# A stack of feed-forward, RWKV and mLSTM layers with final normalization

A Trainium2 kernel in Tile, and a series of changes to it. Each change is traced through the code, then its result is given.

The kernel keeps eight feature tiles `self.x` in SBUF and runs feed-forward, RWKV and mLSTM stages over them, with the tokens cut into two parts by `PARTS`. Dense products split weights and activations into high and low F32R halves, and `mm3` adds three matmuls into one PSUM bank for each block. In the RWKV stage, `rwkv_slots` interleaves dense units with generators that carry the recurrence chunk by chunk, and these share banks tagged `ps`, `pq`, `pd`, `pc` and `b`. VectorE, ScalarE and GpSimd evacuate or transform the results, and DMAs bring in weights and states. Tile derives the semaphores from tile accesses and slot releases, and manual NoSync edges add a chosen issue order on PE.

## The inputs

The reference program's inputs, by name, type and shape:

~~~text
x_prompt: float32 [1, 512, 1024]
x_sample: float32 [8, 4, 1024]
state_rwkv_S: float32 [1, 8, 16, 64, 64]
state_rwkv_shift: float32 [1, 8, 1024]
state_mlstm_C: float32 [1, 8, 8, 128, 64]
state_mlstm_n: float32 [1, 8, 8, 64]
state_mlstm_m: float32 [1, 8, 8]
state_mlstm_conv: float32 [1, 8, 3, 1024]
norm_ffa: float32 [2, 1024]
ffa_wg: float32 [2, 1024, 2816]
ffa_wu: float32 [2, 1024, 2816]
ffa_wd: float32 [2, 2816, 1024]
norm_mix: float32 [2, 1024]
norm_ffb: float32 [2, 1024]
ffb_wg: float32 [2, 1024, 2816]
ffb_wu: float32 [2, 1024, 2816]
ffb_wd: float32 [2, 2816, 1024]
rw_mu: float32 [1, 6, 1024]
rw_wr: float32 [1, 1024, 1024]
rw_wk: float32 [1, 1024, 1024]
rw_wv: float32 [1, 1024, 1024]
rw_wo: float32 [1, 1024, 1024]
rw_w0: float32 [1, 1024]
rw_w1: float32 [1, 1024, 64]
rw_w2: float32 [1, 64, 1024]
rw_a0: float32 [1, 1024]
rw_a1: float32 [1, 1024, 64]
rw_a2: float32 [1, 64, 1024]
rw_g1: float32 [1, 1024, 160]
rw_g2: float32 [1, 160, 1024]
rw_k_k: float32 [1, 1024]
rw_k_a: float32 [1, 1024]
rw_r_k: float32 [1, 16, 64]
rw_gn_w: float32 [1, 1024]
rw_gn_b: float32 [1, 1024]
ml_w_in: float32 [1, 1024, 3088]
ml_b_if: float32 [1, 16]
ml_conv_w: float32 [1, 4, 1024]
ml_conv_b: float32 [1, 1024]
ml_norm_w: float32 [1, 1024]
ml_w_out: float32 [1, 1024, 1024]
norm_final: float32 [1024]
~~~

## The kernel

This version passes the check below. Parts that the changes do not touch are left out, as marked.

~~~python
import math
from contextlib import ExitStack, contextmanager
import numpy as np
import concourse.bass as bass
import concourse.tile as tile
from concourse import mybir
F32 = mybir.dt.float32
F32R = mybir.dt.float32r
F16 = mybir.dt.float16
AF = mybir.ActivationFunctionType
ALU = mybir.AluOpType
PSUM = bass.MemoryType.PSUM
DRAM = bass.MemoryType.DRAM
P = 128
D = 1024
KT = 8
FT = 22
TP = 512
NB = 8
NS = 4
TS = NB * NS
TT = TP + TS
HA = TP // 2
HB = TT - HA
OFF = 20000
SPS = 4
NMX = 19
NT1 = 3
NOG = 5
NX = 4
WW = 512
NW = 4
FILL = {0: 4, 1: 4, 2: 1, 3: 4, 5: 3, 14: 3}
FILL2 = {5: 3, 6: 3, 9: 4}
PARTS = (slice(0, HA), slice(HA, TT))
NPAIR = 8
ND = NPAIR // 2
NA2 = 10
CH = 64
NCH = TP // CH
MLC = 128
NMLC = TP // MLC
EPS = 1e-6
GN_EPS = 64e-5
DECAY = math.exp(-0.5)
NEG = -1.0e30
VEC = {}
# ... lines 48 to 53 left out
NVEC = _nv
def blocks(w, mw):
    kd, md = w.shape
    kt, mt = -(-kd // P), -(-md // mw)
    out = np.zeros((mt, P, kt, mw), w.dtype)
    full = np.zeros((kt * P, mt * mw), w.dtype)
    full[:kd, :md] = w
    out[...] = full.reshape(kt, P, mt, mw).transpose(2, 1, 0, 3)
    return out.reshape(mt, P, kt * mw)
def feat(v):
    return np.asarray(v).reshape(-1, P).T
# ... lines 65 to 117 left out
CONSTS = const_arrays()
C_ALL = ("ident", "ones")
C_RW = ("bones", "cen", "maskg", "masks", "bds", "seqm")
C_RW2 = ("emask",)
C_ML = ("cmask", "csmask", "qmask", "seqm")
def pack(names):
    cols, at, parts = {}, 0, []
    for n in names:
        a = CONSTS[n]
        cols[n] = (at, at + a.shape[1])
        at += a.shape[1]
        parts.append(a)
    return cols, np.ascontiguousarray(np.concatenate(parts, 1))
PACKS = {"c_all": pack(C_ALL), "c_rw": pack(C_RW), "c_rw2": pack(C_RW2), "c_ml": pack(C_ML),
         "c_scan": pack(("scanm",)), "c_mscan": pack(("mscan",)), "c_lsel": pack(("lsel",))}
def lay_out(inp):
# ... lines 134 to 162 left out
    v = np.zeros((P, NVEC), np.float32)
    def put(n, arr):
        v[:, VEC[n]:VEC[n] + arr.shape[1]] = arr
    for i in range(2):
        put(f"nfa{i}", feat(inp["norm_ffa"][i]))
        put(f"nm{i}", feat(inp["norm_mix"][i]))
        put(f"nfb{i}", feat(inp["norm_ffb"][i]))
    put("nfin", feat(inp["norm_final"]))
    put("mu", feat(inp["rw_mu"][0]))
    for n, s in (("w0", "rw_w0"), ("a0", "rw_a0"), ("kk", "rw_k_k"), ("ka", "rw_k_a"), ("rk", "rw_r_k"),
                 ("gnw", "rw_gn_w"), ("gnb", "rw_gn_b")):
        put(n, feat(inp[s][0]))
    put("cw", feat(inp["ml_conv_w"][0]))
    put("cb", feat(inp["ml_conv_b"][0]))
    put("mnw", feat(inp["ml_norm_w"][0]))
    bif = inp["ml_b_if"][0]
    v[0:8, VEC["bif"]] = bif[:8]
# ... lines 180 to 192 left out
OUT = {"yT": (KT, P, TT), "o_shift": (P, KT * 9), "pS": (NPAIR, P, 64), "sS": (NPAIR, P, NB * 64),
# ... lines 194 to 211 left out
    def __init__(self, d, by):
        self.d, self.by = d, by
    def __getitem__(self, k):
        return self.d[k + self.by]
class Unit:
    def __init__(self, *parts):
        self.parts = parts
    def __call__(self):
        for _, f in self.parts:
            f()
class Plain:
    def __init__(self, t, engine):
        self.t, self.engine = t, engine
    def matmul(self, *a, **k):
        return self.put(self.engine.matmul, a, k)
    def transpose(self, *a, **k):
        return self.put(self.engine.transpose, a, k)
    def put(self, f, a, k):
        with self.t.tc.high_priority(-self.t.off):
            return self.t.ordered(f(*a, **k))
class Trunk:
    def __init__(self, tc, nc, a, o, pool):
        self.tc, self.nc, self.a, self.o, self.pool = tc, nc, a, o, pool
        self.n = 0
        self.last = None
        self.hn = {}
        self.V, self.S, self.G, self.T = nc.vector, nc.scalar, nc.gpsimd, nc.tensor
        self.off, self.PT = 0, Plain(self, nc.tensor)
        self.order, self.in_order = None, False
        self.gens = {}
    def tile(self, tag, bufs, shape, dt=F32):
        self.n += 1
        return self.pool.tile(shape, dt, tag=tag, name=f"{tag}_{self.n}", bufs=bufs)
    def local(self, tag, bufs, shape, dt=F32):
        self.n += 1
        return self.lp.tile(shape, dt, tag=tag, name=f"{tag}_{self.n}", bufs=bufs)
    def unit(self, tag, bufs, dt=F32):
        return self.local(tag, bufs, [P, TT], dt)
    def a2(self, dt=F32):
        return self.tile("a2", NA2, [P, 2, TT], dt)
    def t1(self, w=HB):
        return self.tile("t1", NT1, [P, HB])[:, :w]
    def bank(self, tag, bufs, dt=F32):
        self.n += 1
        return self.psum.tile([P, 512], dt, tag=tag, name=f"{tag}_{self.n}", bufs=bufs)
    def ps(self):
        return self.bank("ps", self.nps)
    def sm(self):
        return self.bank("sm", 6)
    @contextmanager
    def scope(self, name, nps=8):
        old = (getattr(self, "lp", None), getattr(self, "psum", None), getattr(self, "nps", None))
        with self.tc.tile_pool(name=name, bufs=1) as self.lp:
            if nps:
                self.nps = nps
                with self.tc.tile_pool(name=name + "_ps", bufs=1, space=PSUM) as self.psum:
                    yield
            else:
                yield
        self.lp, self.psum, self.nps = old
    def vec(self, name, k, rows=slice(0, P)):
        c = VEC[name] + k
        return self.vecs[rows, c:c + 1]
    def load(self, name):
        a = self.a[name]
        t = self.tile("c_" + name, 1, list(a.shape))
        self.nc.sync.dma_start(t, a)
        return t
    def load_pack(self, name, make):
        a = self.a[name]
        t = make("c_" + name, 1, list(a.shape))
        self.nc.sync.dma_start(t, a)
        for n, (b, e) in PACKS[name][0].items():
            setattr(self, n, t[:, b:e])
    def setup(self):
        self.vecs = self.load("vecs")
        self.early = self.tile("wr", 3, [P, 1024])
        self.nc.sync.dma_start(self.early[:, :WW], self.a["f0a_g"][0][:, :WW])
        self.x = [self.tile("x", 8, [P, TT]) for _ in range(KT)]
# ... lines 291 to 294 left out
        cs = self.tile("epsc", 1, [P, 4])
# ... lines 296 to 298 left out
    def load_x(self, i, ks=range(KT)):
        for k in ks:
            self.nc.sync.dma_start(self.x[k][:, PARTS[i]], self.a["xT"][k][:, PARTS[i]])
    def weight(self, ap):
        w = ap.shape[-1]
        raw, self.early = self.early, None
        if raw is None:
            raw = self.tile("wr", 3, [P, 1024])
            self.nc.sync.dma_start(raw[:, :w], ap)
        parts = []
        for c in range(0, w, WW):
            n = min(WW, w - c)
            parts.append([self.tile(t, NW, [P, WW], F32R)[:, :n] for t in ("wh", "wl")])
            self.split(*parts[-1], raw[:, c:c + n])
        def part(c):
            q, b = divmod(c.start, WW)
            return [t[:, b:b + c.stop - c.start] for t in parts[q]]
        return part
    def split(self, dst_h, dst_l, src):
        self.S.copy(dst_h, src)
        self.V.tensor_tensor(dst_l, src, dst_h, op=ALU.subtract)
    def mm3(self, out, wh, wl, xh, xl, start, stop):
        T = self.PT if self.off else self.T
        first = T.matmul(out, wh, xh, start=start, stop=False)
        T.matmul(out, wh, xl, start=False, stop=False)
        last = T.matmul(out, wl, xh, start=False, stop=stop)
        if not self.off and self.in_order:
            if self.order is not None:
                self.after(first, self.order)
            self.order = last
    def dense(self, ap, xs, evac, mw=P):
        wt = self.weight(ap)
        for i, hs in enumerate(PARTS):
            ps = self.ps()[:mw, :hs.stop - hs.start]
            for k in range(KT):
                c = slice(k * mw, (k + 1) * mw)
                self.mm3(ps, *wt(c), xs[k][0][:, hs], xs[k][1][:, hs], k == 0, k == KT - 1)
            evac(i, hs, ps)
    def squares(self, k, hs, acc):
        sq = acc if k == 0 else self.t1(hs.stop - hs.start)
        self.S.activation(sq, self.x[k][:, hs], AF.Square)
        if k:
            self.V.tensor_tensor(acc, acc, sq, op=ALU.add)
    def factor(self, ps, rs, keep=False):
        if keep:
            self.act(rs, ps, AF.Ln, scale=1.0 / D, bias=self.eps)
            self.act(rs, rs, AF.Exp, scale=-0.5)
        else:
            self.last = self.S.activation(rs, ps, AF.Sqrt, scale=1.0 / D, bias=self.eps)
            self.V.reciprocal(rs, rs)
    def norm_factor(self, rs, ps, keep=False):
        ps = ps[:, :rs.shape[-1]]
        self.T.matmul(ps, self.ones, rs, start=True, stop=True)
        self.factor(ps, rs, keep)
    def norm_split(self, g, parts=PARTS):
        ts = [self.a2(F32R) for _ in range(KT)]
        rs = [self.tile("rms", 2, [P, HB])[:, :hs.stop - hs.start] for hs in parts]
        for hs in parts:
            self.split_scaled(g, hs, [(t[:, 0, hs], t[:, 1, hs]) for t in ts])
        for i, hs in enumerate(parts):
            for k in range(KT):
                self.squares(k, hs, rs[i])
        return [(t[:, 0, :], t[:, 1, :]) for t in ts], rs
    def split_scaled(self, g, hs, dst):
        for k, (hi, lo) in enumerate(dst):
            gv = self.vec(g, k)
            self.S.activation(hi, self.x[k][:, hs], AF.Identity, scale=gv)
            self.V.scalar_tensor_tensor(lo, self.x[k][:, hs], gv, hi.bitcast(F32), op0=ALU.mult, op1=ALU.subtract)
    def ffn(self, name, g, parts=PARTS):
# ... lines 368 to 370 left out
        parts = [(hs, slice(hs.start - lo_, hs.stop - lo_), hs.stop - hs.start) for hs in parts]
        for m in range(FT):
            wg = self.weight(self.a[name + "_g"][m])
            wu = self.weight(self.a[name + "_u"][m])
            hh, hl = [self.local("h", 44, [P, TT], F32R)[:, :hi_ - lo_] for _ in range(2)]
            for i, (hs, ds, w_) in enumerate(parts):
                pg, pu = self.ps(), self.ps()
                for ps, wt in ((pg, wg), (pu, wu)):
                    for k in range(KT):
                        c = slice(k * P, (k + 1) * P)
                        self.mm3(ps[:, :w_], *wt(c), xs[k][0][:, hs], xs[k][1][:, hs], k == 0, k == KT - 1)
                if m == 0:
                    self.norm_factor(rs[i], self.ps())
                s, w = self.t1(w_), self.t1(w_)
                self.V.tensor_tensor(s, pg[:, :w_], rs[i], op=ALU.mult)
                self.V.tensor_tensor(w, pu[:, :w_], rs[i], op=ALU.mult)
                self.last = self.S.activation(s, s, AF.Silu)
                self.G.tensor_tensor(s, s, w, op=ALU.mult)
                self.split(hh[:, ds], hl[:, ds], s)
            hs_.append((hh, hl))
            if m == 1 and name == "f0a":
                self.load_x(1)
        kb = (0, 8, 16, FT)
        for m in range(KT):
            pss = [self.ps() for _ in parts]
            def rows(b):
                return self.weight(self.a[name + "_d"][m][:, kb[b] * P:kb[b + 1] * P])
            def part(b, i, w):
                hs, ds, w_ = parts[i]
                for k in range(kb[b], kb[b + 1]):
                    c = slice((k - kb[b]) * P, (k - kb[b] + 1) * P)
                    self.mm3(pss[i][:, :w_], *w(c), hs_[k][0][:, ds], hs_[k][1][:, ds], k == 0, k == FT - 1)
                if b == 2:
                    self.V.scalar_tensor_tensor(self.x[m][:, hs], pss[i][:, :w_], 0.5, self.x[m][:, hs], op0=ALU.mult, op1=ALU.add)
            if m < KT - 1:
                for b in range(3):
                    w = rows(b)
                    for i in range(len(parts)):
                        part(b, i, w)
            else:
                ws = [rows(b) for b in range(3)]
                for i in range(len(parts)):
                    for b in range(3):
                        part(b, i, ws[b])
    def hm(self, w, tag="hm"):
        return self.local(tag, self.nhm[tag], [P, HB], F32R)[:, :w]
    def ffn_units(self, name, g, i, groups=(0, 8, 15, FT)):
        V, S, G = self.V, self.S, self.G
        hs = PARTS[i]
        w_ = hs.stop - hs.start
        xs = []
        rs = self.tile("rms", 2, [P, HB])[:, :w_]
        h = {}
        def start():
            for k in range(KT):
                early = i == 0 and k < NX
                xs.append([self.local("xs", 2 * NX, [P, HA], F32R) if early else self.rk(i, F32R) for _ in range(2)])
            self.split_scaled(g, hs, xs)
            for k in range(KT):
                self.squares(k, hs, rs)
            self.norm_factor(rs, self.bank("pd", 2), True)
        def up(m):
            ps = []
            def half(n):
                ps.append(self.bank("pd", 2)[:, :w_])
                self.part_dense(self.weight(self.a[name + n][m]), ps[-1], xs)
            def second():
                half("_u")
                s, w, e = self.t1(w_), self.t1(w_), self.t1(w_)
                V.tensor_tensor(s, ps[0], rs, op=ALU.mult)
                V.tensor_tensor(w, ps[1], rs, op=ALU.mult)
                self.sigmoid(e, s)
                G.tensor_tensor(s, s, w, op=ALU.mult)
                G.tensor_tensor(s, s, e, op=ALU.mult)
                h[m] = [self.hm(w_) for _ in range(2)]
                self.split(*h[m], s)
            return Unit((24, lambda: half("_g")), (24, second))
        def down(m, k0, k1):
            wt = self.weight(self.a[name + "_d"][m][:, k0 * P:k1 * P])
            ps = self.bank("pd", 2)
            self.part_dense(wt, ps[:, :w_], [h[k] for k in range(k0, k1)])
            V.scalar_tensor_tensor(self.x[m][:, hs], ps[:, :w_], 0.5, self.x[m][:, hs], op0=ALU.mult, op1=ALU.add)
        us = [start]
        for k0, k1 in zip(groups, groups[1:]):
            us += [up(m) for m in range(k0, k1)]
            us += [Unit((3 * (k1 - k0), lambda m=m, k0=k0, k1=k1: down(m, k0, k1))) for m in range(KT)]
        return us
    def dense_units(self, ap, xs, evac):
        wt = []
        def unit(i, hs):
            if not wt:
                wt.append(self.weight(ap))
            ps = self.ps()[:, :hs.stop - hs.start]
            n = ap.shape[-1] // P
            for k in range(n):
                x = xs[k]
                self.mm3(ps, *wt[0](slice(k * P, (k + 1) * P)), x[0][:, hs], x[1][:, hs], k == 0, k == n - 1)
            evac(i, hs, ps)
        return [lambda i=i, hs=hs: unit(i, hs) for i, hs in enumerate(PARTS)]
    def project_units(self, name, ys, half):
        units = []
        for m in range(KT):
            def evac(i, hs, ps, m=m):
                self.V.tensor_tensor(self.x[m][:, hs], ps, self.x[m][:, hs], op=ALU.add)
            ks = slice(half * 4 * P, (half + 1) * 4 * P)
            units += self.dense_units(self.a[name][m][:, ks], Shift(ys, half * 4), evac)
        return units
    def final(self):
        rs = [self.tile("rms", 2, [P, HB])[:, :hs.stop - hs.start] for hs in PARTS]
        with self.tc.high_priority(2000):
            for k in range(KT):
                for i, hs in enumerate(PARTS):
                    self.squares(k, hs, rs[i])
            for i, hs in enumerate(PARTS):
                self.norm_factor(rs[i], self.ps())
                w = hs.stop - hs.start
                per = 2 * TT // w
                for k0 in range(0, KT, per):
                    ks = range(k0, min(KT, k0 + per))
                    y = self.a2().rearrange("p a b -> p (a b)")[:, :len(ks) * w].rearrange("p (k t) -> p k t", k=len(ks))
                    for k in ks:
                        t, x, g = y[:, k - k0], self.x[k][:, hs], self.vec("nfin", k)
                        if k % 3 == 0:
                            self.S.activation(t, x, AF.Copy, scale=g)
                            self.G.tensor_tensor(t, t, rs[i], op=ALU.mult)
                        else:
                            self.V.scalar_tensor_tensor(t, x, g, rs[i], op0=ALU.mult, op1=ALU.mult)
                    self.nc.sync.dma_start(self.o["yT"][k0:ks.stop].rearrange("k p t -> p k t")[:, :, hs], y)
    def rwkv(self, before=None, after=None):
        with self.scope("rw", nps=1):
# ... lines 501 to 504 left out
            with self.tc.tile_pool(name="spill", bufs=1, space=DRAM) as dp:
                self.saved = [dp.tile([P, TT], F32, tag=f"xs{k}", name=f"xs{k}", bufs=1) for k in range(KT)]
                self.r, self.k, self.y = [[{}, {}] for _ in range(3)]
                self.v = [[t[:, hs] for t in self.x] for hs in PARTS]
                self.d, self.quad, self.st, self.xt, self.uv = [{} for _ in range(5)]
                self.chain, self.chain_y = [self.bank("pc", 2) for _ in range(2)]
                self.nhm = {"mx": NMX, "hm": 8}
                with self.scope("rw1", nps=0):
# ... lines 513 to 544 left out
    def step(self, n=1):
        for f in self.todo[:n]:
            f()
        del self.todo[:n]
    def in_pool(self, pool, tag, bufs, shape, dt=F32):
        self.n += 1
        return pool.tile(shape, dt, tag=tag, name=f"{tag}_{self.n}", bufs=bufs)
    @staticmethod
    def by_seq(t):
        return t.rearrange("p (b t) -> p b t", t=NS)
    @staticmethod
    def by_chunk(t):
        return t[:, :HA].rearrange("p (c t) -> p c t", t=CH)
    def rwkv_setup(self):
        nc, V, S = self.nc, self.V, self.S
        em = self.tile("wr", 3, [P, 1024])[:, :448]
# ... lines 561 to 578 left out
    def rk(self, i, dt=F32):
        return self.rp(f"rk{i}", 17, [P, PARTS[i].stop - PARTS[i].start], dt)
    def rwkv_norm(self, i):
# ... lines 582 to 585 left out
        rs = self.tile("rms", 2, [P, HB])[:, :hs.stop - hs.start]
        for k in range(KT):
            self.squares(k, hs, rs)
        self.norm_factor(rs, self.bank("pd", 2), True)
        for k in range(KT):
            V.scalar_tensor_tensor(self.x[k][:, hs], self.x[k][:, hs], self.vec("nm0", k), rs, op0=ALU.mult, op1=ALU.mult)
# ... lines 592 to 602 left out
        else:
            t = self.rp("gm", 2, [P, 2048])
            self.dx = [t[:, k * HA:(k + 1) * HA] for k in range(KT)]
        sub = lambda *t: self.G.tensor_tensor(*t, op=ALU.subtract)
# ... lines 607 to 616 left out
    def rwkv_mix(self, c, i):
        V, S = self.V, self.S
        r = []
        for k, d in enumerate(self.dx):
            xn = self.x[k][:, PARTS[i]]
            h, l = [self.hm(xn.shape[-1], "mx") for _ in range(2)]
            m = self.local("m", 3, [P, HB])[:, :xn.shape[-1]]
            V.scalar_tensor_tensor(m, d, self.vec("mu", c * 8 + k), xn, op0=ALU.mult, op1=ALU.add)
            S.copy(h, m)
            (self.G if k % 2 else V).tensor_tensor(l, m, h.bitcast(F32), op=ALU.subtract)
            r.append((h, l))
        return r
    def ordered(self, r):
        if self.in_order:
            if self.order is not None:
                self.after(r, self.order)
            self.order = r
        return r
    def part_dense(self, w, ps, xs, mw=P):
        for k in range(len(xs)):
            c = slice(k * mw, (k + 1) * mw)
            self.mm3(ps, *w(c), xs[k][0], xs[k][1], k == 0, k == len(xs) - 1)
    def rwkv_project(self, n, c, i):
        hs = PARTS[i]
        xs = []
        def unit(m):
            ps = self.bank("pd", 2)[:, :hs.stop - hs.start]
            self.part_dense(self.weight(self.a["r_w" + n][m]), ps, xs)
            if n == "v":
                t = self.v[i][m]
            else:
                t = getattr(self, n)[i][m] = self.rk(i)
            self.S.copy(t, ps)
        return [Unit((0, lambda: xs.extend(self.rwkv_mix(c, i))))] + [lambda m=m: unit(m) for m in range(KT)]
    def rwkv_low_rank(self, i):
        S = self.S
# ... lines 653 to 655 left out
        def mix(c):
            xs[c] = self.rwkv_mix(c, i)
        def unit(n, c, mw, rows, dst):
            ps = self.bank("pd", 2)[:mw, :w]
            self.part_dense(self.weight(self.a[n][0]), ps, xs[c], mw)
            t = self.t1(HB)[rows, :w]
            if c == 1:
# ... lines 663 to 671 left out
            else:
                self.sigmoid(t, ps[rows])
            if dst is None:
                hi = self.hm(w, "mx")
                S.copy(hi[:96], t)
# ... lines 677 to 687 left out
    def rwkv_first(self, i):
        low, k = self.rwkv_low_rank(i), self.rwkv_project("k", 2, i)
        return ([Unit((0, lambda: self.rwkv_norm(i)))] + low[:4] + self.rwkv_project("r", 0, i) + k[:5],
                k[5:] + low[4:] + self.rwkv_project("v", 3, i))
    def keep_table(self):
        self.pre = self.S.preload_act_table_set("natural_log_exp_and_others")
        if self.last is not None:
            self.after(self.pre, self.last)
    def sigmoid(self, out, in_):
        self.act(out, in_, AF.Exp, scale=-1.0)
        self.G.tensor_scalar(out, out, 1e18, None, op0=ALU.min)
        self.act(out, out, AF.Ln, bias=self.one[:out.shape[0]])
        self.act(out, out, AF.Exp, scale=-1.0)
    def after(self, later, earlier):
        self.tc.add_manual_dep(later.ins if hasattr(later, "ins") else later,
                               (earlier.ins if hasattr(earlier, "ins") else earlier).name,
                               mybir.DependencyInfo(mybir.DependencyClass.NoSync, mybir.DependencyReason.DATA),
                               reason="order")
    def act(self, out, in_, func, **kw):
        r = self.S.activation(out, in_, func, **kw)
        if func in (AF.Exp, AF.Ln):
            self.after(r, self.pre)
        return r
    def rwkv_ahead(self, m):
        if m < 2 * ND:
            self.d[m] = []
            for a in range(2):
                yield from self.rwkv_prep(2 * (m % ND) + a, m // ND, self.d[m])
    def rwkv_square(self, m):
        if m < 2 * ND:
            yield from self.rwkv_quad(m, self.d[m])
    def rwkv_value(self, m):
        if m < 2 * ND:
            uv = self.rp("uv", 2, [P, 1024]).rearrange("p (a c h v) -> p a c h v", a=2, c=4, h=2)
            for a in range(2):
                yield from self.rwkv_tokens(2 * (m % ND) + a, m // ND, self.d[m][a]["v"], uv[:, a])
            self.uv[m] = uv
    def rwkv_samples(self, m):
        i, j = divmod(m, ND)
        for a in range(2):
            yield from self.rwkv_sample(2 * j + a, self.d[m][a])
    def rwkv_finishes(self, m):
        i, j = divmod(m, ND)
        for a in range(2):
            yield from self.rwkv_finish(2 * j + a, i, m)
    def begin(self, name, gen):
        self.gens[name] = [gen, next(gen, None)]
    def advance(self, name):
        g = self.gens[name]
        g[1] = next(g[0], None)
        if g[1] is None:
            del self.gens[name]
    def drain(self, *names):
        for name in names:
            while name in self.gens:
                self.advance(name)
    def rwkv_phase(self, places):
        with self.tc.high_priority(OFF):
            self.off = OFF
            seen = set()
            for name in list(self.gens):
                place = self.gens[name][1]
                if place in places and (place == "s" or place not in seen):
                    seen.add(place)
                    self.advance(name)
            self.off = 0
    def rwkv_slots(self, t0, t1):
        todo = [p for u in self.todo for p in (u.parts if isinstance(u, Unit) else ((24, u),))]
        self.todo = []
        total, left, n = sum(c for c, _ in todo), 0, 2 * SPS * (t1 - t0)
        done, k = 0, 0
        self.in_order = True
        def dense():
            nonlocal done, k
            k += 1
            while todo and done + todo[0][0] / 2 <= total * k / n:
                c, f = todo.pop(0)
                done += c
                f()
        for t in range(t0, t1):
            m, c = divmod(t, 4)
            i, j = divmod(m, ND)
            with self.tc.high_priority(OFF):
                self.off = OFF
                if c == 0:
                    self.drain("quad", "px", "value", "ahead", "sample")
                    if m + 1 < 2 * ND:
                        self.begin("px", self.rwkv_rows(m + 1))
                        self.begin("quad", self.rwkv_square(m + 1))
                        if m + 1 != ND:
                            self.begin("value", self.rwkv_value(m + 1))
                    if i:
                        self.begin("sample", self.rwkv_samples(m))
                if c == 2:
                    self.begin("ahead", self.rwkv_ahead(m + 2))
                self.begin("chunk", self.rwkv_chunk(m, c))
                self.off = 0
            for q in range(SPS):
                self.rwkv_phase(("s",))
                dense()
                self.rwkv_phase(("pq", "ps"))
                dense()
            with self.tc.high_priority(OFF):
                self.off = OFF
                self.drain("chunk")
                if c == 3:
                    self.drain("finish", "sample")
                    self.begin("finish", self.rwkv_finishes(m))
                if t == 4 * ND or t == 8 * ND - 1:
                    self.drain("finish")
                self.off = 0
        while todo:
            todo.pop(0)[1]()
        self.in_order = False
    def all_of(self, gen):
        for _ in gen:
            pass
    def rwkv_out(self, i):
        hs = PARTS[i]
        w = hs.stop - hs.start
        ys = [self.y[i][k] for k in range(KT)]
        def unit(m):
            self.nc.sync.dma_start(self.x[m][:, hs], self.saved[m][:, hs])
            ps = self.bank("pd", 2)[:, :w]
            self.part_dense(self.weight(self.a["r_wo"][m]), ps, ys)
            self.V.tensor_tensor(self.x[m][:, hs], ps, self.x[m][:, hs], op=ALU.add)
        return [lambda m=m: unit(m) for m in range(KT)]
    def low_rank(self, tag, ap):
        w = ap.shape[-1]
        raw = self.raw[:, :w]
        hi, lo = [self.rp(tag + t, 1, [P, w], F32R) for t in "hl"]
        self.nc.sync.dma_start(raw, ap)
        self.split(hi, lo, raw)
        return hi, lo
    def rwkv_prep(self, j, i, out_):
        nc, V, S, G, T = self.nc, self.V, self.S, self.G, self.PT
        R = (slice(0, 64), slice(64, 128))
# ... lines 825 to 832 left out
        for e, rows in enumerate(R):
            yield "s"
            ps = self.bank("pq", 1)[:, :w]
            self.mm3(ps, wa2[0][rows], wa2[1][rows], hwa[rows, 0, hs], hwa[rows, 1, hs], True, True)
            self.act(swa[:, e], ps, AF.Exp, scale=-1.0, bias=der[:, 8 + e * 8 + j:9 + e * 8 + j])
        V.tensor_scalar(swa, swa, 1e18, None, op0=ALU.min)
# ... lines 839 to 847 left out
        S.activation(q, k, AF.Square, scale=self.vec("kk", j))
        yield "pq"
        ps = self.bank("pq", 1)[:, :w]
        T.matmul(ps, self.bones, q, start=True, stop=True)
        V.tensor_scalar(q, ps, 1e-24, None, op0=ALU.max)
# ... lines 853 to 880 left out
    def rwkv_quad(self, m, ds):
        V, S, G, T = self.V, self.S, self.G, self.PT
        R = (slice(0, 64), slice(64, 128))
        W = 8 * CH
# ... lines 885 to 891 left out
        def each(f):
            for q in range(8):
                for g in range(2):
                    f(R[g], slice(q * CH, (q + 1) * CH), slice(W + q * CH, W + (q + 1) * CH))
# ... lines 896 to 913 left out
        def part(l):
            e = self.rp("e", 2, [P, W], F16)
            G.tensor_tensor(q8(e), q8(nh), wide(em(l)), op=ALU.mult)
            return e
# ... lines 918 to 943 left out
        def residual(r, a, b):
            T.matmul(pr[r, a], id16[r], id16[r], start=True, stop=False)
            T.matmul(pr[r, a], nl[r, a], ti[r, a], start=False, stop=False)
            T.matmul(pr[r, a], nh[r, a], ti[r, a], start=False, stop=True)
# ... lines 948 to 957 left out
    def rwkv_rows(self, m):
        self.xt[m] = xt = self.rp("xt", 2, [P, 1024])
        for a, d in enumerate(self.d[m]):
            yield "pq"
            px = self.bank("pq", 1)
            for i in range(4):
                self.PT.transpose(px[:, i * P:(i + 1) * P], d["xc"][:, i].rearrange("p x t -> p (x t)"), self.ident)
            self.S.copy(xt[:, a * 512:(a + 1) * 512], px)
    def wide_bank(self):
        self.n += 1
        return self.psum.tile([P, 1024], F32, tag="b", name=f"b_{self.n}", bufs=1)
    def rwkv_tokens(self, j, i, v, uv):
        V, S, T = self.V, self.S, self.PT
        R = (slice(0, 64), slice(64, 128))
# ... lines 972 to 985 left out
    def rwkv_chunk(self, m, c):
        V, S, T = self.V, self.S, self.PT
        R = (slice(0, 64), slice(64, 128))
        gm, tf, xt = self.quad[m]
        uv = self.uv[m]
        ds = self.d[m]
        st = self.st.get((m - ND) if c == 0 else m)
        arc, pc = [d["arc"] for d in ds], [d["pc"][:, c:c + 1] for d in ds]
        col = lambda a: slice(a * 64, (a + 1) * 64)
        reg = lambda z: self.chain[:, z * P:(z + 1) * P]
        pairs = [(a, h) for a in range(2) for h in range(2)]
        if st is not None:
            sp = self.rp("sp", 1, [P, P])
            for a in range(2):
                S.activation(sp[:, col(a)], st[:, col(a)], AF.Copy, scale=pc[a])
        pr, pu, pn = reg(c % 2), reg(2), reg(3)
        yield "s"
        for a in range(2):
            for h in range(2):
                T.matmul(pr[R[1 - h], col(a)], gm[R[h], a, c, 1 - h, 0:64], uv[R[h], a, c, h, :], start=True, stop=st is None)
            for h in range(2 if st is not None else 0):
                T.matmul(pr[R[1 - h], col(a)], arc[a][R[h], c, 0, :], st[R[h], col(a)], start=False, stop=True)
        rhs = self.rp("sm", 3, [P, P])
        V.tensor_copy(rhs, pr)
        yield "s"
        for a in range(2):
            for g in (1, 0):
                T.matmul(pu[R[g], col(a)], tf[R[g], (a * 4 + c) * CH:(a * 4 + c + 1) * CH], rhs[R[g], col(a)], start=True, stop=True)
        two = lambda t: t.rearrange("p (a v) -> p a v", a=2)
        V.tensor_copy(uv[R[1], :, c, 0, :], two(pu[R[1]]))
        S.copy(uv[R[0], :, c, 1, :], two(pu[R[0]]))
        yield "s"
        for a, h in pairs:
            z = (a * 4 + c) * P + h * 64
            T.matmul(pn[R[h], col(a)], xt[:, z:z + 64], uv[:, a, c, h, :], start=True, stop=True)
        out = lambda a: slice(a * 4 * CH + c * CH, a * 4 * CH + (c + 1) * CH)
        py = self.chain_y
        for a in range(2):
            for h in range(2):
                T.matmul(py[R[h], out(a)], uv[:, a, c, h, :], gm[:, a, c, 1 - h, 64:128], start=True, stop=st is None)
            for h in range(2 if st is not None else 0):
                T.matmul(py[R[h], out(a)], st[R[h], col(a)], arc[a][R[h], c, 1, :], start=False, stop=True)
        sn = self.rp("stp", ND, [P, P]) if m < ND and c == 3 else self.rp("sm", 3, [P, P])
        for a in range(2):
            if st is None:
                V.tensor_scalar(sn[:, col(a)], pn[:, col(a)], pc[a], None, op0=ALU.mult)
            else:
                V.scalar_tensor_tensor(sn[:, col(a)], pn[:, col(a)], pc[a], sp[:, col(a)], op0=ALU.mult, op1=ALU.add)
        if c == 3:
            for a in range(2):
                S.copy(ds[a]["y"][:, :HA], py[:, a * HA:(a + 1) * HA])
        self.st[m] = sn
    def rwkv_sample(self, j, d):
        nc, V, S, G, T = self.nc, self.V, self.S, self.G, self.T
        R = (slice(0, 64), slice(64, 128))
        Q = (slice(0, 32), slice(32, 64))
        H = slice(0, 64)
        T = self.PT
        xs, ars, y, v, pl = d["xs"], d["ars"], d["y"], d["v"], d["pc"][:, 4:]
        t5 = lambda: self.local("sa", 5, [P, P])
        t6 = lambda: self.local("sb", 3, [P, 64])
        s0 = self.local("s0", 1, [P, 512])
        nc.sync.dma_start(s0, self.a["S0"][j])
        s0v = s0.rearrange("p (b v) -> p b v", b=NB)
        gm = t5().rearrange("p (h t) -> p h t", h=2)
        yield "s"
        pg = self.ps(), self.bank("pq", 1)
        pa = pg[0][:, 64:128]
        for h in range(2):
            T.matmul(pg[h][H, :64], xs[R[h]].rearrange("p x t -> p (x t)"),
                     ars[R[h]].rearrange("p x t -> p (x t)"), start=True, stop=True)
        for b in range(NB):
            for h in range(2):
                T.matmul(pa[R[h], b * 8:(b + 1) * 8], s0v[R[h], b, :],
                         ars[R[h], :, b * NS:(b + 1) * NS], start=True, stop=True)
        for h in range(2):
            V.tensor_tensor(gm[H, 1 - h, :], pg[h][H, :64], self.masks[H], op=ALU.mult)
        a0 = t5()
        S.copy(a0[:, :64].rearrange("p (x b t) -> p x b t", x=2, t=NS),
               pa.rearrange("p (b x t) -> p x b t", x=2, t=NS))
        nt = t5()
        V.tensor_tensor(nt[H, :64].rearrange("p (h t) -> p h t", h=2), gm[H, :, 0:32],
                        self.bds[H].rearrange("p (h t) -> p h t", h=2), op=ALU.mult)
        V.tensor_tensor(xs.rearrange("p x (b t) -> p x b t", t=NS), xs.rearrange("p x (b t) -> p x b t", t=NS),
                        pl.unsqueeze(1).unsqueeze(3).to_broadcast([P, 2, NB, NS]), op=ALU.mult)
        vd = nt[:, 64:128]
# ... lines 1072 to 1083 left out
        for h in range(2):
            T.matmul(pr[Q[1 - h], :64], gm[Q[h], 1 - h, 0:32], uv[Q[h], h, :], start=True, stop=False)
            T.matmul(pr[Q[1 - h], :64], a0[R[h], 0:32], self.ident[R[h], R[h]], start=False, stop=True)
        rhs = t6()
        S.copy(rhs[H], pr[H, :64])
# ... lines 1089 to 1091 left out
            pu = self.ps()
            T.matmul(pu[H, :64], nt[H, :64], cur[H], start=True, stop=True)
            if it < 2:
                cur = t6()
                V.tensor_tensor(cur[H], rhs[H], pu[H, :64], op=ALU.add)
            else:
                V.tensor_tensor(uv[Q[1], 0, :], rhs[Q[1]], pu[Q[1], :64], op=ALU.add)
                V.tensor_tensor(uv[Q[0], 1, :], rhs[Q[0]], pu[Q[0], :64], op=ALU.add)
        yield "s"
        py = self.bank("pq", 1)
        for h in range(2):
            T.matmul(py[R[h], :32], uv[H, h, :], gm[H, 1 - h, 32:64], start=True, stop=True)
        V.tensor_tensor(y[:, HA:], py[:, :32], a0[:, 32:64], op=ALU.add)
        G.tensor_tensor(s0v, s0v, pl.unsqueeze(2).to_broadcast([P, NB, 64]), op=ALU.mult)
        pn = self.ps()
        for h in range(2):
            yield "s"
            um = self.local("um", 1, [64, 512])
            G.tensor_tensor(um.rearrange("p (b v) -> p b v", b=NB), uv[H, h, :].unsqueeze(1).to_broadcast([64, NB, 64]),
# ... lines 1111 to 1114 left out
    def rwkv_finish(self, j, i, m):
        V, S, T = self.V, self.S, self.PT
# ... lines 1117 to 1143 left out
        ps = pb()[:, :w]
        self.mm3(ps, g2[:, :P], gl, hg[:, 0, hs], hg[:, 1, hs], True, False)
        T.matmul(ps, g2[:96, P:], self.hg3[:, hs], start=False, stop=True)
        V.tensor_tensor(y, y, ps, op=ALU.mult)
        self.y[i][j] = self.rk(i, F32R), self.rk(i, F32R)
        self.split(*self.y[i][j], y)
    def mlstm(self):
        with self.scope("ml", nps=0):
# ... lines 1152 to 1156 left out
            dp = self.tc.tile_pool(name="mspill", bufs=1, space=DRAM)
            dp = self.stack.enter_context(dp)
            self.rows = {n: dp.tile([8, TT], F32, tag="d" + n, name="d" + n, bufs=1) for n in ("c", "wi")}
            with self.scope("ml1"):
                xs, rs = self.norm_split("nm1")
                self.mlstm_inputs(xs, rs)
# ... lines 1163 to 1202 left out
        def evac(i, hs, ps):
            self.norm_factor(rs[i], self.ps())
            for t, b in ((gi, 0), (f, 32)):
                r = slice(b, b + 8)
                V.tensor_tensor(t[E8, hs], ps[r], rs[i][r], op=ALU.mult)
# ... lines 1208 to 1308 left out
            def evac(i, hs, ps, raw=raw, mt=mt):
                if i == 0:
                    raw[0] = self.unit("raw", 2)
                V.tensor_tensor(raw[0][:, hs], ps, rs[i], op=ALU.mult)
                if i == 1:
                    conv(mt, raw[0])
# ... lines 1315 to 1333 left out
    def mlstm_gate(self, h, xs, rs, ogs):
        def evac(i, hs, ps):
            if i == 0:
                ogs[h, 0] = self.rp("og", NOG, [P, TT])
            t = ogs[h, 0]
            self.V.tensor_tensor(t[:, hs], ps, rs[i], op=ALU.mult)
            if i == 1:
                self.S.activation(t, t, AF.Tanh, scale=0.5)
                self.V.tensor_scalar(t, t, 0.5, 0.5, op0=ALU.mult, op1=ALU.add)
                ogs[h] = t
        return self.dense_units(self.a["m_o"][h], xs, evac)
    def mlstm_out(self, h, og):
        y = self.hn[h]
        self.V.scalar_tensor_tensor(y, y, self.vec("mnw", h), og, op0=ALU.mult, op1=ALU.mult)
        hi, lo = self.rp("hi", 8, [P, TT], F32R), self.rp("qk"[h % 2], 5, [P, TT], F32R)
        self.split(hi, lo, y)
        return hi, lo
    def mlstm_weights(self, j):
        V, S, T = self.V, self.S, self.T
        R = (slice(0, 64), slice(64, 128))
# ... lines 1354 to 1394 left out
    def mlstm_states(self, j):
        V, T = self.V, self.T
        R = (slice(0, 64), slice(64, 128))
# ... lines 1398 to 1415 left out
    def mlstm_values(self, j):
        nc, V, S, T = self.nc, self.V, self.S, self.T
        R = (slice(0, 64), slice(64, 128))
# ... lines 1419 to 1508 left out
STAGES = ("f0a", "rwkv", "f0b", "f1a", "mlstm", "f1b", "final")
def program(tc, nc, a, o, stages=STAGES):
    with ExitStack() as stack, tc.tile_pool(name="sb", bufs=1) as pool:
# ... lines 1512 to 1514 left out
        def dense(*fs):
            with t.scope("ffn"):
                for f in fs:
                    f()
# ... lines 1519 to 1525 left out
def kernel(**inputs):
    import concourse.bacc as bacc
    from concourse.bass_utils import run_bass_kernel_spmd
    arrays = {f"in_{k}_dram": v for k, v in lay_out(inputs).items()}
    nc = bacc.Bacc("TRN2", target_bir_lowering=False, num_devices=1, dynamic_dma_scratch_size=1024)
    a = {k[3:-5]: nc.dram_tensor(k, v.shape, F32, kind="ExternalInput").ap() for k, v in arrays.items()}
    o = {k: nc.dram_tensor(f"out_{k}_dram", s, F32, kind="ExternalOutput").ap() for k, s in OUT.items()}
    with tile.TileContext(nc, schedule_with_timeline_sim=True) as tc:
        program(tc, nc, a, o)
    r = run_bass_kernel_spmd(nc, [arrays], core_ids=[0])
    return give_back({k: r.results[0][f"out_{k}_dram"] for k in OUT})
~~~

## The check

Each version is built for the chip and then run in the instruction-level simulator with its race detector on. The run must end, and the outputs must be finite and agree with the reference within bounds. A version can fail by a data race (a PSUM bank conflict among them), a semaphore race, a deadlock, NaN or inf, wrong values, a read of memory that it has not written, or a refusal by the build. The simulator fills memory that was never written with NaN and refuses most reads of bytes that still belong to an earlier tile. Tile gives a tile its slot at its first write; tiles of one tag take their slots in the order in which the code first writes them, while other ready work may be reordered; a deadlock over slots is found when the kernel is built.

## Change 1, to the kernel above

~~~diff
--- before.py
+++ after.py
@@ -749,8 +749,10 @@
                 place = self.gens[name][1]
                 if place in places and (place == "s" or place not in seen):
                     seen.add(place)
+                    if place != "s":
+                        self.order = None
                     self.advance(name)
-            self.off = 0
+            self.off, self.group = 0, False
     def rwkv_slots(self, t0, t1):
         todo = [p for u in self.todo for p in (u.parts if isinstance(u, Unit) else ((24, u),))]
         self.todo = []
~~~

The change sets `self.order` to None before `rwkv_phase` advances a generator at a place other than "s", and sets `self.group` to False at the end. Two things are to be checked: whether matmuls accumulating in a shared PSUM bank keep their order across each cut in the edge chain, and whether tiles tagged `pq`, `ps` and `pd` can all still obtain slots when work moves across it.

`ordered` and `mm3` link PE instructions through `self.after`, whose edge is `DependencyClass.NoSync`: it fixes a place in the schedule and carries no semaphore wait. The cut stands just before `self.advance(name)`, so it falls between two pieces of traced work. `part_dense` goes from `k == 0` to its last block in one call, and the three matmuls of `mm3` write the same `out`, which orders them by overlap. `rwkv_chunk` does use `self.chain` and `self.chain_y` on both sides of cuts. Each is one tile in one bank, and Tile serializes accesses to a tile's bank in code order. The `start=True` for `a` equal to 1 therefore stays behind the accumulation for `a` equal to 0.

The bank tags in the printed RWKV lines take one `ps`, one `pq`, two `pd`, two `pc` and two banks of `b`: eight of eight. First writes within a tag keep the code's order, which the diff leaves alone. The remaining waits are data flow, slot releases and fewer edges, a subset of the waits in a kernel that builds. A subset of waits without a circle has none. Setting `self.group` emits no instruction.

Verdict: it passes the check.

Result: the version passed the check.

## Change 2, to the kernel above

~~~diff
--- before.py
+++ after.py
@@ -223,12 +223,11 @@
     def __init__(self, t, engine):
         self.t, self.engine = t, engine
     def matmul(self, *a, **k):
-        return self.put(self.engine.matmul, a, k)
+        with self.t.tc.high_priority(-self.t.off):
+            return self.engine.matmul(*a, **k)
     def transpose(self, *a, **k):
-        return self.put(self.engine.transpose, a, k)
-    def put(self, f, a, k):
         with self.t.tc.high_priority(-self.t.off):
-            return self.t.ordered(f(*a, **k))
+            return self.engine.transpose(*a, **k)
 class Trunk:
     def __init__(self, tc, nc, a, o, pool):
         self.tc, self.nc, self.a, self.o, self.pool = tc, nc, a, o, pool
@@ -237,7 +236,6 @@
         self.hn = {}
         self.V, self.S, self.G, self.T = nc.vector, nc.scalar, nc.gpsimd, nc.tensor
         self.off, self.PT = 0, Plain(self, nc.tensor)
-        self.order, self.in_order = None, False
         self.gens = {}
     def tile(self, tag, bufs, shape, dt=F32):
         self.n += 1
@@ -319,13 +317,9 @@
         self.V.tensor_tensor(dst_l, src, dst_h, op=ALU.subtract)
     def mm3(self, out, wh, wl, xh, xl, start, stop):
         T = self.PT if self.off else self.T
-        first = T.matmul(out, wh, xh, start=start, stop=False)
+        T.matmul(out, wh, xh, start=start, stop=False)
         T.matmul(out, wh, xl, start=False, stop=False)
-        last = T.matmul(out, wl, xh, start=False, stop=stop)
-        if not self.off and self.in_order:
-            if self.order is not None:
-                self.after(first, self.order)
-            self.order = last
+        T.matmul(out, wl, xh, start=False, stop=stop)
     def dense(self, ap, xs, evac, mw=P):
         wt = self.weight(ap)
         for i, hs in enumerate(PARTS):
@@ -448,7 +442,9 @@
         def down(m, k0, k1):
             wt = self.weight(self.a[name + "_d"][m][:, k0 * P:k1 * P])
             ps = self.bank("pd", 2)
-            self.part_dense(wt, ps[:, :w_], [h[k] for k in range(k0, k1)])
+            for k in range(k0, k1):
+                c = slice((k - k0) * P, (k - k0 + 1) * P)
+                self.mm3(ps[:, :w_], *wt(c), h[k][0], h[k][1], k == k0, k == k1 - 1)
             V.scalar_tensor_tensor(self.x[m][:, hs], ps[:, :w_], 0.5, self.x[m][:, hs], op0=ALU.mult, op1=ALU.add)
         us = [start]
         for k0, k1 in zip(groups, groups[1:]):
@@ -626,16 +622,10 @@
             (self.G if k % 2 else V).tensor_tensor(l, m, h.bitcast(F32), op=ALU.subtract)
             r.append((h, l))
         return r
-    def ordered(self, r):
-        if self.in_order:
-            if self.order is not None:
-                self.after(r, self.order)
-            self.order = r
-        return r
-    def part_dense(self, w, ps, xs, mw=P):
-        for k in range(len(xs)):
+    def part_dense(self, w, ps, xs, mw=P, first=True, last=True):
+        for k in range(KT):
             c = slice(k * mw, (k + 1) * mw)
-            self.mm3(ps, *w(c), xs[k][0], xs[k][1], k == 0, k == len(xs) - 1)
+            self.mm3(ps, *w(c), xs[k][0], xs[k][1], first and k == 0, last and k == KT - 1)
     def rwkv_project(self, n, c, i):
         hs = PARTS[i]
         xs = []
@@ -756,7 +746,6 @@
         self.todo = []
         total, left, n = sum(c for c, _ in todo), 0, 2 * SPS * (t1 - t0)
         done, k = 0, 0
-        self.in_order = True
         def dense():
             nonlocal done, k
             k += 1
@@ -798,7 +787,6 @@
                 self.off = 0
         while todo:
             todo.pop(0)[1]()
-        self.in_order = False
     def all_of(self, gen):
         for _ in gen:
             pass
~~~

The change removes the manual edges that chained PE instructions, makes `part_dense` loop over `KT` blocks, and gives `down` its own loop over `k0` to `k1`. Two things are to be checked: whether every remaining `part_dense` caller supplies exactly `KT` operand pairs and weight blocks, and whether accumulation order in shared banks and progress over slots hold without those edges.

`rwkv_mix` returns one pair per entry of `self.dx`, which the printed branch builds with `for k in range(KT)`. `ffn_units` appends `xs` over `range(KT)`, and `rwkv_out` builds `ys` over the same eight. Their weights come from 1024-row matrices, which `blocks` cuts into eight blocks of `mw` columns. The short lists occur in `down`: the groups 0, 8, 15, 22 hold 8, 7 and 7 blocks. Its own loop indexes the weight by `(k - k0) * P`, starts at `k == k0` and stops at `k1 - 1`, so no block is missed or overrun.

The removed edges were `DependencyClass.NoSync` and carried no semaphore wait. The three matmuls of `mm3` write one `out`, so overlap orders them. Tile serializes accesses to the bank of `self.chain` and of `self.chain_y` in code order, which keeps a later `start=True` from clearing bits between an earlier start and its accumulation. For slots, first writes in each tag keep code order. The waits left are a subset of those in a kernel that builds, so no circle can form over `pd`, `pq` or `ps`.

Verdict: it passes the check.

Result: the version passed the check.

## Change 3, on top of change 2

~~~diff
--- before.py
+++ after.py
@@ -236,6 +236,7 @@
         self.hn = {}
         self.V, self.S, self.G, self.T = nc.vector, nc.scalar, nc.gpsimd, nc.tensor
         self.off, self.PT = 0, Plain(self, nc.tensor)
+        self.order, self.group = None, False
         self.gens = {}
     def tile(self, tag, bufs, shape, dt=F32):
         self.n += 1
@@ -408,7 +409,7 @@
                         part(b, i, ws[b])
     def hm(self, w, tag="hm"):
         return self.local(tag, self.nhm[tag], [P, HB], F32R)[:, :w]
-    def ffn_units(self, name, g, i, groups=(0, 8, 15, FT)):
+    def ffn_units(self, name, g, i, groups=(0, 6, 11, 17, FT)):
         V, S, G = self.V, self.S, self.G
         hs = PARTS[i]
         w_ = hs.stop - hs.start
~~~

The change splits the `FT` hidden blocks of `ffn_units` into four groups instead of three by default, and adds the attributes `order` and `group`. Two things are to be checked: whether each group's `hm` tiles fit their slots until its last `down` has read them, and whether the `down` units together add every hidden block exactly once to `self.x[m]`, with weight slices matching each group.

Each `up(m)` writes two `hm` tiles, and every `down` of a group reads all of them, so none is released before the eighth `down`. The two `pd` banks are first written in code order, so the eighth `down` needs an earlier one finished, and that one reads the group's last block. All tiles of a group must therefore be held at once. With 8 blocks that is 16 tiles. The printed `self.nhm` has 8 for `hm`, but the lines with the calls are left out: a call that passes its own groups does not meet the edit, and a call on the default already built with groups of 8, so at least 16 slots are in force there. The new groups hold 6, 5, 6 and 5 blocks, which is 12 tiles at most.

`zip(groups, groups[1:])` gives 0–6, 6–11, 11–17 and 17–22: 22 blocks, each once. `down` slices `k0 * P:k1 * P`, 768 or 640 columns, within `raw`'s 1024. Its blocks of 128 sit inside the 512-column pieces. Each `down` adds 0.5 of its part to `self.x[m]`. Later `up` units still read `xs` and `rs`, both made in `start`, so the earlier additions do not reach them. The new attributes emit no instruction.

Verdict: it passes the check.

Result: the version passed the check.

## Change 4, on top of change 2

~~~diff
--- before.py
+++ after.py
@@ -1037,17 +1037,17 @@
         s0v = s0.rearrange("p (b v) -> p b v", b=NB)
         gm = t5().rearrange("p (h t) -> p h t", h=2)
         yield "s"
-        pg = self.ps(), self.bank("pq", 1)
-        pa = pg[0][:, 64:128]
-        for h in range(2):
-            T.matmul(pg[h][H, :64], xs[R[h]].rearrange("p x t -> p (x t)"),
+        pg = self.ps()
+        pa = pg[:, 128:192]
+        for h in range(2):
+            T.matmul(pg[H, h * 64:(h + 1) * 64], xs[R[h]].rearrange("p x t -> p (x t)"),
                      ars[R[h]].rearrange("p x t -> p (x t)"), start=True, stop=True)
         for b in range(NB):
             for h in range(2):
                 T.matmul(pa[R[h], b * 8:(b + 1) * 8], s0v[R[h], b, :],
                          ars[R[h], :, b * NS:(b + 1) * NS], start=True, stop=True)
         for h in range(2):
-            V.tensor_tensor(gm[H, 1 - h, :], pg[h][H, :64], self.masks[H], op=ALU.mult)
+            V.tensor_tensor(gm[H, 1 - h, :], pg[H, h * 64:(h + 1) * 64], self.masks[H], op=ALU.mult)
         a0 = t5()
         S.copy(a0[:, :64].rearrange("p (x b t) -> p x b t", x=2, t=NS),
                pa.rearrange("p (b x t) -> p x b t", x=2, t=NS))
@@ -1086,7 +1086,7 @@
                 V.tensor_tensor(uv[Q[1], 0, :], rhs[Q[1]], pu[Q[1], :64], op=ALU.add)
                 V.tensor_tensor(uv[Q[0], 1, :], rhs[Q[0]], pu[Q[0], :64], op=ALU.add)
         yield "s"
-        py = self.bank("pq", 1)
+        py = self.ps()
         for h in range(2):
             T.matmul(py[R[h], :32], uv[H, h, :], gm[H, 1 - h, 32:64], start=True, stop=True)
         V.tensor_tensor(y[:, HA:], py[:, :32], a0[:, 32:64], op=ALU.add)
~~~

The change puts both `pg` products of `rwkv_sample` in one `ps` bank, moves `pa` to columns 128 to 192, and takes `py` from `ps` instead of `pq`. Two things are to be checked: whether the `pg` matmuls with operands on `R[0]` and `R[1]` may both write partitions `H` of one bank, and whether each `ps` tile is fully read before the next needs the single slot.

The first `pg` matmul takes `xs[R[0]]` as stationary operand, SBUF partitions 0–63, and the second takes `xs[R[1]]`, partitions 64–127. Each is 64 by 64, so they occupy two row tiles of one tiling mode. Both write `H`, partitions 0–63, at columns 0–63 and 64–127 of a single `ps` bank. They follow each other in the code on one engine, so Tile's serialization of the bank gives them an issue order, with no wait between them. The Trainium skill's page "PSUM — Partial Sum Buffer" states that different row tiles may not write one bank and quadrant together, and that software must synchronize them. Issue order does not do that: the second starts while the first still streams its 64 columns. Disjoint columns do not help.

The `pa` matmuls for `h` equal to 0 then write partitions 0–63 of that bank from row tile 0, a second clash with the row-64 product. The pair inside the `pg` loop is met first, being issued first.

In the printed lines the single `ps` slot is handed on cleanly: `pg` is read into `gm` and `a0`, `pu` into `cur` or `uv`, and `py` into `y` before `pn` is written. The unordered `pg` pair remains a data race.

Verdict: it fails with a data race.

Result: the version failed with a data race.

~~~text
PsumBankConflict: PSUM bank conflict (core 0): PE WRITE(ps_2194_11885) and the earlier PE WRITE(ps_2194_11885) both use PSUM bank 7, partitions 0-31, and nothing orders them: the earlier instruction is PE instruction #7646 and engine PE is only synchronized with PE instructions through #7572. PSUM collision: two Tensor Engine matmuls from different row tiles (stationary operands at SBUF partitions 0 and 64, tiling mode 64x64) write the same PSUM bank quadrant (partitions 0-63 and 0-63) without ordering. The PE array runs different row tiles of one tiling mode concurrently; on trn2 this is NRT error 1004 (PSUM_COLLISION) at 4 or more fp32 columns per matmul and silently wrong sums at 1-2 columns. Order the two with a semaphore wait, or put them on different banks. (neuron-cc's scheduler fences such pairs, in a pass concourse does not run; Tile serializes the accesses to each PSUM bank.)
[cut]
~~~
